# A change to a kernel

A Trainium2 kernel in Tile. Each change is traced through the code before it is run; then its result is given, and at the end why.

## The inputs

From the reference program:

~~~python
D_MODEL = 1024
BATCH = 1
SEQ = 256
DEPTH = 1
CTX_LEN = 256
GRID_W = 64
N_RET_HEADS = 4
RET_QK_DIM = 256
RET_V_DIM = 512
RET_CHUNK = 128
N_MLA_HEADS = 8
MLA_Q_RANK = 384
MLA_KV_RANK = 256
MLA_QK_NOPE = 128
MLA_QK_ROPE = 64
MLA_V_DIM = 128
Q_BLOCK = 128
N_EXPERTS = 32
TOP_K = 4
D_FF_EXPERT = D_MODEL
SWIGLU_LIMIT = 7.0
SWIGLU_ALPHA = 1.702
MOE_BLOCK = 128
ROPE_BASE = 10000.0
EPS = 1e-6
IN_COLS = (2 * N_RET_HEADS * RET_QK_DIM + 2 * N_RET_HEADS * RET_V_DIM
           + MLA_Q_RANK + MLA_KV_RANK + MLA_QK_ROPE + 2 * D_MODEL)
kernel_name = 'hybrid_retention_mla_moe_dit_block'
~~~

The reference program's inputs, by name, type and shape:

~~~text
x: float32 [1, 256, 1024]
c: float32 [1, 1024]
ctx: float32 [1, 256, 1024]
c_ctx: float32 [1024]
norm1_g: float32 [1, 1024]
norm2_g: float32 [1, 1024]
ada_w: float32 [1, 1024, 6144]
ada_b: float32 [1, 6144]
w_in: float32 [1, 1024, 8896]
ret_decay_fwd: float32 [1, 4]
ret_decay_bwd: float32 [1, 4]
mla_q_norm_g: float32 [1, 384]
mla_w_uq: float32 [1, 384, 1536]
mla_kv_norm_g: float32 [1, 256]
mla_w_ukv: float32 [1, 256, 2048]
w_branch_ret: float32 [1, 2048, 1024]
w_branch_mla: float32 [1, 1024, 1024]
w_out: float32 [1, 1024, 1024]
router_w: float32 [1, 1024, 32]
router_b: float32 [1, 32]
exp_w_gu: float32 [1, 32, 1024, 2048]
exp_b_gu: float32 [1, 32, 2048]
exp_w_down: float32 [1, 32, 1024, 1024]
exp_b_down: float32 [1, 32, 1024]
final_norm_g: float32 [1024]
~~~

## The kernel

This version passes the check below. Parts that the changes do not touch are left out, as marked.

~~~python
import math
from contextlib import ExitStack
import numpy as np
import concourse.bass as bass
import concourse.tile as tile
from concourse import mybir
from concourse._compat import with_exitstack
F32 = mybir.dt.float32
F32R = mybir.dt.float32r
BF = mybir.dt.bfloat16
I32 = mybir.dt.int32
AF = mybir.ActivationFunctionType
OP = mybir.AluOpType
# ... lines 14 to 17 left out
TA = 512
KD = D // 128
RH = 4
MH = 8
E = 32
CAP = 64
EG = 2
NBLK = T // CAP
RINGS = 4, 2, 1, 8, 2
WR = 10
AHEAD = 2
# ... lines 29 to 31 left out
C_GR, C_GM = 6848, 7872
# ... lines 33 to 36 left out
def rope_tables():
    def tab(half):
# ... lines 39 to 41 left out
        c = np.stack([np.stack([np.cos(a), np.cos(a)], 1) for a in ang], 1)
        s = np.stack([np.stack([-np.sin(a), np.sin(a)], 1) for a in ang], 1)
# ... lines 44 to 49 left out
def hybrid_block(ctx: ExitStack, tc: tile.TileContext, A, out, dbg=None):
    nc = tc.nc
    dbg = dbg or {}
    def enter(stack, name, bufs=1, **kw):
        return stack.enter_context(tc.tile_pool(name=name, bufs=bufs, **kw))
    def dump(name, ap):
        if name in dbg:
            nc.gpsimd.dma_start(dbg[name], ap)
    cst = enter(ctx, "cst")
    keep = enter(ctx, "keep")
    psum = enter(ctx, "psum", space=PSUM)
    order = ctx.enter_context(ExitStack())
    order.enter_context(tc.manual_schedule(engines={mybir.EngineType.PE}))
    inner = ExitStack()
    inner.enter_context(tc.manual_schedule(engines={mybir.EngineType.Activation, mybir.EngineType.DVE, mybir.EngineType.Pool}))
    def pt_(shape=(128, 512)):
        return psum.tile(list(shape), F32, name="ps", bufs=8)
    front = ExitStack()
# ... lines 68 to 75 stand in the diff
    mla = ExitStack()
    mk = enter(mla, "mk")
    start = ExitStack()
    sp = enter(start, "sp")
    def wtile4():
        return wr.tile([128, 1024], F32, name="w4")
# ... lines 82 to 88 left out
    nc.sync.dma_start(crow[0:8], A["c"].rearrange("o (k p) -> (o k) p", p=128))
    nc.scalar.dma_start(crow[8:16], A["c_ctx"].rearrange("(k p) -> k p", p=128))
    nc.sync.dma_start(adab, A["ada_b"].rearrange("o (r n) -> (o r) n", n=512))
    nc.gpsimd.iota(jp, pattern=[[1, 128]], base=0, channel_multiplier=-1)
    nc.gpsimd.dma_start(grow[0:8], A["norm1_g"].rearrange("o (k p) -> (o k) p", p=128))
    nc.gpsimd.dma_start(grow[8:16], A["norm2_g"].rearrange("o (k p) -> (o k) p", p=128))
    nc.gpsimd.dma_start(grow[16:19], A["mla_q_norm_g"].rearrange("o (k p) -> (o k) p", p=128))
    nc.gpsimd.dma_start(grow[19:21], A["mla_kv_norm_g"].rearrange("o (k p) -> (o k) p", p=128))
    for i, n in enumerate(("ret_decay_fwd", "ret_decay_bwd")):
        src = A[n]
        nc.gpsimd.dma_start(dec[:, i], bass.AP(tensor=src.tensor, offset=src.offset, ap=[[0, 128], [1, RH]]))
    warm = sp.tile([128, 1], F32, name="warm")
# ... lines 101 to 109 stand in the diff
    nc.vector.tensor_scalar(ident, jp, 0.0, None, op0=OP.is_equal)
    upper = cst.tile([128, 128], BF, name="upper")
    nc.vector.tensor_scalar(upper, jp, 0.0, None, op0=OP.is_gt)
    ones = cst.tile([128, 128], BF, name="ones")
    nc.vector.memset(ones, 1.0)
# ... lines 115 to 120 left out
    nc.vector.tensor_tensor(fold, fold, ident[:, 64:96], op=OP.add)
    nc.vector.tensor_tensor(fold, fold, ident[:, 96:128], op=OP.add)
    foldb = cst.tile([128, E], BF, name="foldb")
    nc.vector.tensor_copy(foldb, fold)
    pick = cst.tile([128, 128], F32, name="pick")
# ... lines 126 to 134 stand in the diff
    def transpose(dst, src):
        n = src.shape[0]
        nc.tensor.transpose(dst, src, ident[:n, :n])
    def rsqrt(p, ss, n, mul, name="rs_y"):
        v = p.tile([128, n], F32, name="rs_v")
# ... lines 140 to 146 left out
        nc.vector.tensor_tensor(y.bitcast(I32), magic[:, :n], b, op=OP.subtract)
        for _ in range(3):
# ... lines 149 to 153 left out
            for i in range(n):
                c = slice(i, i + 1)
                nc.vector.scalar_tensor_tensor(t[:, c], y[:, c], w[:, c], y[:, c], op0=OP.mult, op1=OP.mult)
            for i in range(n):
                c = slice(i, i + 1)
# ... lines 159 to 164 left out
    rp = pt_()
# ... lines 166 to 171 left out
    def gain_cols():
        rp = pt_()
# ... lines 174 to 180 left out
    def step(fn, spec=None):
        steps.append((spec, fn))
    def run_steps():
        specs = [s for s, _ in steps if s]
        loads = [[]]
        for s in specs:
# ... lines 187 to 197 stand in the diff
            w, nk, n, raw = loaded[len(ready)]
            if raw:
                ready.append((w,))
            else:
                ready.append([y[:, :nk * n].rearrange("p (k n) -> p k n", k=nk) for y in split(w[:, :nk * n], nk * n)])
        def split_to(n):
            while len(ready) <= at[0]:
                split_next()
            while len(ready) < len(loaded) and sum(len(r) == 2 for r in ready[at[0] + 1:]) < n:
                split_next()
        ahead.append(split_to)
        for spec, fn in steps:
            while len(loaded) < min(at[0] + WR, len(loads) - 1):
                *others, weight = loads[len(loaded)]
                for other in others:
                    other()
                loaded.append(load(*weight))
# ... lines 215 to 223 left out
    def load(src, r0, nk, pieces, raw=False):
        n = sum(p[1] for p in pieces)
        w = wtile4()
        v = w[:, :nk * n].rearrange("p (k n) -> p k n", k=nk)
        o = 0
        if len(pieces) > 1 and len({p[1] for p in pieces}) == 1 and nk == 1:
            (c0, cn), (c1, _) = pieces
# ... lines 231 to 239 left out
    def split(src, n):
        hi = wp.tile([128, 1024], F32R, name="whi")
        lo = wp.tile([128, 1024], F32R, name="wlo")
        nc.scalar.activation(hi[:, :n], src, AF.Copy)
        nc.vector.tensor_tensor(lo[:, :n], src, hi[:, :n].bitcast(F32), op=OP.subtract)
        return hi, lo
    def split_ps(hi, lo, ps):
        nc.scalar.activation(hi, ps, AF.Copy)
        nc.vector.tensor_tensor(lo, ps, hi.bitcast(F32), op=OP.subtract)
    def mm3(ps, a, b, start, stop):
        nc.tensor.matmul(ps, a[0], b[0], start=start, stop=False, skip_group_check=True)
        nc.tensor.matmul(ps, a[0], b[1], start=False, stop=False, skip_group_check=True)
        nc.tensor.matmul(ps, a[1], b[0], start=False, stop=stop, skip_group_check=True)
    B = {}
    def bank(*names, shape=(128, 512)):
        for n in names:
            B[n] = pt_(shape)
    def ada_bias(ps, r):
        nc.tensor.matmul(ps, ident[0:12, r:r + 1].to_broadcast([12, 32]), adab, start=True, stop=False)
    def ada_half(h, ks):
        for k in ks:
# ... lines 261 to 270 left out
            step(f, (A["ada_w"][0], 128 * k, 1, [(512 * h, 512), (1024 + 512 * h, 512)], True))
    def ada_out(h):
        s = slice(64 * h, 64 * h + 64)
        ap0 = B["ap0"]
        nc.vector.tensor_copy(ada0[s, 0:256], ap0[s, 0:256])
        nc.scalar.activation(ada0[s, 256:512], ap0[s, 256:512], AF.Copy)
    def ada_mod(h):
        s = slice(64 * h, 64 * h + 64)
        ps = pt_((128, 4, 2, 32))
        for c in range(4):
            nc.tensor.transpose(ps[:, c].rearrange("p a b -> p (a b)"), ada0[s, 128 * c:128 * c + 128], ident[s, s])
        ks = slice(4 * h, 4 * h + 4)
        nc.vector.scalar_tensor_tensor(mod1[:, 0, :, ks], ps[:, :, 1, 0:2].rearrange("p k r -> p r k"), 1.0,
                                       g1c[:, None, ks].to_broadcast([128, 2, 4]), op0=OP.add, op1=OP.mult)
        nc.vector.tensor_copy(mod1[:, 1, :, ks], ps[:, :, 0, 0:2].rearrange("p k r -> p r k"))
    def ada_step(q, k):
        for i in range(2):
            def f(w, i=i):
# ... lines 289 to 296 left out
                if k == KD - 1 and i == 1:
                    nc.scalar.activation(ada[:, q], B["ada"], AF.Copy)
            step(f, (A["ada_w"][0], 128 * k, 1, [(2048 * (q + 1) + 1024 * i, 1024)], True))
    xT = sp.tile([128, KD, TA], F32, name="xT")
    def norm_rows():
# ... lines 302 to 306 left out
        for t in range(4):
            xt = x0[:, t]
            if t % 2:
                nc.scalar.activation(xt, xt, AF.Copy, scale=r1[:, t:t + 1])
            else:
                nc.vector.tensor_scalar(xt, xt, r1[:, t:t + 1], None, op0=OP.mult)
    def xn_transposes(u):
        for k2 in range(KD // 2):
            ps = pt_((128, 2, 256))
# ... lines 316 to 319 left out
            dst = xT[:, 2 * k2:2 * k2 + 2, 256 * u:256 * u + 256]
            if k2 % 2:
                nc.scalar.activation(dst, ps, AF.Copy)
            else:
                nc.vector.tensor_copy(dst, ps)
    hh = hp.tile([128, KD, TA], F32R, name="hh")
    hl = hp.tile([128, KD, TA], F32R, name="hl")
    def modulate(u, ks):
        for k in ks:
            s = slice(256 * u, 256 * u + 256)
            hf = sp.tile([128, 256], F32, name="hf", bufs=4)
# ... lines 331 to 334 left out
            nc.vector.tensor_tensor(hl[:, k, s], hf, hh[:, k, s].bitcast(F32), op=OP.subtract)
            if "hT" in dbg:
                nc.gpsimd.dma_start(dbg["hT"][:, k, s], hf)
    def project(pieces, jobs, kks, mid=None, at=None):
        for k2 in kks:
            def f(hi, lo, k2=k2):
                for k in range(2):
                    kk = 2 * k2 + k
                    for n, (name, cut, t, a, b, first) in enumerate(jobs):
                        if mid and at == (k, n):
                            mid()
                        s = slice(128 * t, 128 * t + 128)
                        mm3(cut(B[name]), (hh[:, kk, s], hl[:, kk, s]), (hi[:, k, a:b], lo[:, k, a:b]),
                            start=(kk == 0 and first), stop=(kk == KD - 1))
            step(f, (A["w_in"][0], 256 * k2, 2, pieces))
    def whole(p):
        return p
    def project_lat(c0, names, kks=range(4)):
        if kks[0] == 0:
            step(lambda: bank(*names))
        project([(c0, 512)], [(n, whole, t, 0, 512, True) for t, n in enumerate(names)], kks)
    def matmul2(names, wname, r0, c0, src, k0, first, last):
        def f(hi, lo):
            ah, al = src()
            for t in range(2):
                s = slice(128 * t, 128 * t + 128)
                for k in range(2):
                    mm3(B[names[t]], (ah[:, k0 + k, s], al[:, k0 + k, s]), (hi[:, k], lo[:, k]),
                        start=(first and k == 0), stop=(last and k == 1))
        step(f, (A[wname][0], r0, 2, [(c0, 512)]))
# ... lines 365 to 370 left out
    def load_rows(u, name):
        step(None, lambda: nc.sync.dma_start(x0[:, 2 * u:2 * u + 2], A[name].rearrange("o (t p) d -> p (o t) d", p=128)))
    def keep_warm(n):
        for _ in range(n):
# ... lines 375 to 397 left out
    load_rows(1, "ctx")
# ... lines 399 to 418 left out
    step(lambda: ahead.__setitem__(0, AHEAD))
    project_cq(range(2, 4))
    M = {}
    def open_mla():
        dump("mod1", mod1)
# ... lines 424 to 430 stand in the diff
            for p in range(p0, 96, 32):
                r = slice(p, p + 32)
                nc.gpsimd.tensor_tensor(bg[r], bg[r], bgu[r], op=OP.subtract)
                nc.gpsimd.tensor_copy(bgu[r], bg[r])
        start.close()
        M["mp"] = enter(mla, "mp", reuse_waits="tile")
        M["mp2"] = enter(mla, "mp2", 2, reuse_waits="tile")
        mp = M["mp"]
# ... lines 439 to 445 stand in the diff
        return M["mp2"].tile(list(shape), F32, name="t2k", bufs=6)
    def cq_norm():
        open_mla()
        mp = M["mp"]
        sq = mp.tile([128, 2], F32, name="sq")
# ... lines 451 to 453 left out
        rq = rsqrt(mp, sq, 2, 1.0 / 384)
        M["n"] = []
        for t in range(2):
            n = t2k([128, 384])
            nc.vector.tensor_scalar(n, B[PCQ[t]][:, :384], rq[:, t:t + 1], None, op0=OP.mult)
            M["n"].append(n)
    def cq_rows():
        cqh, cql = M["cq"]
        for t in range(2):
            ps = pt_((128, 3, 128))
# ... lines 464 to 466 left out
            nc.vector.tensor_tensor(f, ps, qgc[:, :, None].to_broadcast([128, 3, 128]), op=OP.mult)
            s = slice(128 * t, 128 * t + 128)
            split_ps(cqh[:, :, s], cql[:, :, s], f)
    def ckv_norm():
        mp = M["mp"]
        sk = mp.tile([128, 4], F32, name="sk")
        for t in range(4):
            junk = t2k([128, 512])
# ... lines 475 to 482 stand in the diff
                nc.scalar.activation(n, B[PKV[t]][:, :256], AF.Copy, scale=rk[:, t:t + 1])
            M["n"].append(n)
        kr = t2k([128, 4, 2, 64])
        M["kr"] = kr
        for t in range(4):
            raw = B[PKV[t]][:, 256:320]
            if t < 2:
                xr = raw.rearrange("p (c h f) -> p c h f", c=2, h=2)
                tm = M["mp2"].tile([128, 2, 2, 16], F32, name="krt")
# ... lines 492 to 500 left out
    def ckv_rows():
        ckh, ckl = M["ck"]
        for u in range(2):
            ps = pt_((128, 2, 256))
            for i in range(2):
                for k in range(2):
                    transpose(ps[:, k, 128 * i:128 * i + 128], M["n"][2 * u + i][:, 128 * k:128 * k + 128])
            f = t2k([128, 2, 256])
            nc.vector.tensor_tensor(f, ps, kvgc[:, :, None].to_broadcast([128, 2, 256]), op=OP.mult)
            s = slice(256 * u, 256 * u + 256)
            split_ps(ckh[:, :, s], ckl[:, :, s], f)
# ... lines 512 to 519 stand in the diff
    step(cq_norm)
    project_ckv(range(2, 4))
    step(cq_rows)
    project_lat(C_GM, ("gm0", "gm1"), range(0, 1))
    step(ckv_norm)
    project_lat(C_GM, ("gm0", "gm1"), range(1, 3))
    step(ckv_rows)
    project_lat(C_GM, ("gm0", "gm1"), range(3, 4))
    step(lambda: gate_mla_out(0))
    sinm4 = sinm.rearrange("p (c h f) -> p c h f", h=2, f=16)
    def q_up(pair):
        def part(hi, lo, ks):
            cqh, cql = M["cq"]
            for i in range(2):
                s = slice(192 * i, 192 * i + 128)
                for k in ks:
                    mm3(B["pq"][:, i], (hi[:, k % 2, s], lo[:, k % 2, s]), (cqh[:, k], cql[:, k]),
                        start=(i + k == 0), stop=(k == 2))
            if ks[-1] == 2:
                qn = M["q", pair] = [M["mp2"].tile([128, 2, 256], F32R, name=n) for n in ("qnh", "qnl")]
                split_ps(qn[0], qn[1], B["pq"])
            for t in range(2):
                s = slice(128 * t, 128 * t + 128)
                for k in ks:
                    b = [w[:, k % 2].rearrange("p (i n) -> p i n", i=2)[:, :, 128:192] for w in (hi, lo)]
                    mm3(B["pr"][:, t], (cqh[:, k, s], cql[:, k, s]), b, start=(t + k == 0), stop=(k == 2))
# ... lines 546 to 549 left out
        def f2(hi, lo):
            part(hi, lo, (2,))
            pr = B["pr"]
            prf = pr.rearrange("p a b c -> p (a b c)")
            pr4 = prf.rearrange("p (c h f) -> p c h f", h=2, f=16)
            ta = M["mp"].tile([128, 256], F32, name="ta")
            tb = M["mp"].tile([128, 8, 2, 16], F32, name="tb")
# ... lines 557 to 573 stand in the diff
            ckh, ckl = M["ck"]
            kn = []
            for i in range(2):
                pk = pt_()
# ... lines 578 to 588 stand in the diff
                    t = 2 * u + j
                    s = slice(128 * t, 128 * t + 128)
# ... lines 591 to 597 stand in the diff
        qnh, qnl = M["q", pair]
        M["pe"] = {}
        for t in range(2):
            s = slice(128 * t, 128 * t + 128)
            pss = [pt_(), pt_()]
# ... lines 603 to 610 stand in the diff
                nc.vector.tensor_reduce(st[:, 0:1], psc, axis=AX.X, op=OP.max)
                nc.vector.tensor_scalar(st[:, 1:2], st[:, 0:1], -MLA_SCALE, None, op0=OP.mult)
                pe = t2k([128, TA])
                nc.scalar.activation(pe, psc, AF.Exp, bias=st[:, 1:2], scale=MLA_SCALE, accum_out=st[:, 2:3])
                M["pe"][t, i] = pe, st
# ... lines 616 to 640 stand in the diff
                nc.vector.tensor_copy(z, po[:, :256])
                nc.gpsimd.dma_start(dbg["mT"][:, head], z)
    q_up(0)
    npair = MH // 2
    for pair in range(npair):
        kv_up(pair)
        if pair == 0:
            step(q_rot)
        step(lambda pair=pair: scores(pair))
        if pair + 1 < npair:
# ... lines 651 to 661 stand in the diff
    nlgb = ls[:, 2, 1]
    def log_decay():
        ma = M["mp"].tile([128, 4, 2, RH], F32, name="ma")
        ts, tt = nc.gpsimd.tensor_scalar, nc.gpsimd.tensor_tensor
        ts(ma[:, 2], dec, 0.0, None, op0=OP.min)
        ts(ma[:, 3], dec, 0.0, None, op0=OP.max)
        tt(ma[:, 0], ma[:, 2], ma[:, 3], op=OP.subtract)
# ... lines 669 to 671 left out
        tt(ma[:, 1], ma[:, 1], ma[:, 2], op=OP.mult)
        tt(ma[:, 2], ma[:, 1], ma[:, 1], op=OP.mult)
        ts(ma[:, 3], ma[:, 2], 1.0 / 17, 1.0 / 15, op0=OP.mult, op1=OP.add)
        for c in (13, 11, 9, 7, 5, 3, 1):
            tt(ma[:, 3], ma[:, 3], ma[:, 2], op=OP.mult)
            ts(ma[:, 3], ma[:, 3], 1.0 / c, None, op0=OP.add)
        tt(ma[:, 3], ma[:, 3], ma[:, 1], op=OP.mult)
        ts(ma[:, 3], ma[:, 3], -2.0, None, op0=OP.mult)
        ts(ma[:, 0], dec, 0.0, None, op0=OP.min)
        tt(lg, ma[:, 0], ma[:, 3], op=OP.add)
        ts(lg256, lg, 256.0, None, op0=OP.mult)
        ts(ls[:, 2], lg, -1.0, None, op0=OP.mult)
        dump("lg", lg)
    step(log_decay)
    def branch_mla_out(c):
        cs = slice(512 * c, 512 * c + 512)
# ... lines 688 to 690 left out
    for c in range(2):
        step(lambda: bank("bm0", "bm1"))
        for k2 in range(4):
            matmul2(("bm0", "bm1"), "w_branch_mla", 256 * k2, 512 * c, lambda: M["mT"], 2 * k2, k2 == 0, k2 == 3)
        step(lambda c=c: branch_mla_out(c))
    ret, ret_early = ExitStack(), ExitStack()
    rows_pool = ExitStack()
# ... lines 698 to 706 stand in the diff
    def rows_back(ks):
        for k in ks:
            for dst, srct in zip(R["ht"], (hh, hl)):
                ps = pt_((128, 4, 128))
                for t in range(4):
                    transpose(ps[:, t], srct[:, k, 128 * t:128 * t + 128].bitcast(F32))
                if srct is hh:
                    nc.scalar.activation(dst[:, :, 128 * k:128 * k + 128], ps, AF.Copy)
                else:
                    nc.vector.tensor_copy(dst[:, :, 128 * k:128 * k + 128], ps)
    def r_rows():
        rh = R["qp"].tile([128, 4, 256], F32R, name="ath")
        rl = R["qp"].tile([128, 4, 256], F32R, name="atl")
        for t in range(2):
            ps = pt_((128, 4, 128))
            for j in range(4):
                transpose(ps[:, j], R["r"][t][:, 128 * j:128 * j + 128])
            s = slice(128 * t, 128 * t + 128)
            split_ps(rh[:, :, s], rl[:, :, s], ps)
        R["rr"] = rh, rl
    def branch(h, c, done):
        def f():
            bank("pb0", "pb1")
            if h == c == 0:
                R["acc"] = R["qp"].tile([128, 2, D], F32, name="acc_r")
# ... lines 732 to 738 left out
    def add_branch(h):
        def f(c, t, dst, ps):
            if h == 0:
                nc.scalar.activation(dst, ps, AF.Copy)
            else:
# ... lines 744 to 750 stand in the diff
        nc.gpsimd.tensor_scalar(dl[:, 0:2], diff, 0.0, lf, op0=OP.max, op1=OP.mult)
        nc.gpsimd.tensor_scalar(de, diff, 0.0, nlgb[:, h:h + 1], op0=OP.min, op1=OP.mult)
        nc.gpsimd.tensor_tensor(dl[:, 0:2], dl[:, 0:2], de, op=OP.add)
        nc.scalar.activation(dl[:, 2:4], diff, AF.Exp, scale=lf, bias=lg256[:, 0, h:h + 1])
        de2 = qp2.tile([128, 2, 256], F32, name="tg")
        nc.scalar.activation(de2, diff, AF.Exp, scale=nlgb[:, h:h + 1], bias=lg256[:, 1, h:h + 1])
        nc.scalar.activation(dl[:, 0:2], dl[:, 0:2], AF.Exp)
        nc.gpsimd.tensor_tensor(dl[:, 2:4], dl[:, 2:4], de2, op=OP.add)
        R["dl"] = dl
    def rotate():
        R["ra"] = []
# ... lines 762 to 772 stand in the diff
            nc.vector.tensor_tensor(ra, ra, rb.rearrange("p q c h f -> p q (c h f)"), op=OP.add)
            R["ra"].append(ra)
        kc = R["qp"].tile([128, 2, 512], F32, name="sg")[:, :, 0:256]
# ... lines 776 to 793 stand in the diff
        atl = R["qp"].tile([128, 4, 256], F32R, name="atl")
        qkT, kcT = R["qkT"], R["kcT"]
# ... lines 796 to 804 stand in the diff
            split_ps(ath[:, us], atl[:, us], af)
        R["at"] = ath, atl
    def gate_out():
        sg = R["qp"].tile([128, 2, 512], F32, name="sg")
        for t in range(2):
            pg = B[("pg0", "pg1")[t]]
            tg = R["qp2"].tile([128, 512], F32, name="tg")
# ... lines 812 to 814 left out
    def against_rows(q):
        ath, atl = R["at"]
        hth, htl = R["ht"]
        pgt = pt_((128, 2, 256))
        for i in range(2):
            ds_ = slice(256 * q + 128 * i, 256 * q + 128 * i + 128)
            for j in range(4):
                mm3(pgt[:, i], (hth[:, j, ds_], htl[:, j, ds_]), (ath[:, j], atl[:, j]),
                    start=(j == 0), stop=(j == 3))
        gth = R["qe2"].tile([128, 2, 256], F32R, name="gth")
        gtl = R["qe2"].tile([128, 2, 256], F32R, name="gtl")
        split_ps(gth, gtl, pgt)
        R["gt", q] = gth, gtl
    def values(h, q):
        matmul2(("po0", "po1"), "w_in", 256 * q, C_RV + 512 * h, lambda: R["gt", q], 0, q == 0, q == 3)
    def ret_norm(h):
        so = R["qp"].tile([128, 2], F32, name="so")
        for t in range(2):
            junk = R["qp2"].tile([128, 512], F32, name="tg")
            nc.scalar.activation(junk, B[("po0", "po1")[t]], AF.Square, accum_out=so[:, t:t + 1])
        ro = rsqrt(R["qp"], so, 2, 1.0 / 512)
        nc.vector.tensor_scalar(ro, ro, 0.5, None, op0=OP.mult)
        R["r"] = []
        for t in range(2):
            r = R["qp2"].tile([128, 512], F32, name="r")
# ... lines 840 to 843 left out
            R["r"].append(r)
    def gate_ret_out(c):
        for t in range(2):
            g = R["qp2"].tile([128, 512], F32, name="tg")
            nc.scalar.activation(g, B[("pg0", "pg1")[t]], AF.Tanh, scale=0.5)
            a = R["acc"][:, t, 512 * c:512 * c + 512]
            m = M["acc"][:, t, 512 * c:512 * c + 512]
            nc.vector.scalar_tensor_tensor(a, g, 1.0, a, op0=OP.add, op1=OP.mult)
            nc.vector.tensor_tensor(m, m, a, op=OP.add)
# ... lines 853 to 872 stand in the diff
            branch(h - 1, 0, add_branch(h - 1))
            step(qk_rows)
            branch(h - 1, 1, add_branch(h - 1))
        ada_step(1, 2 * h)
        step(ret_scores)
        ada_step(1, 2 * h + 1)
        project_lat(C_RG + 512 * h, ("pg0", "pg1"))
        step(gate_out)
        if h == RH - 1:
            for c in range(2):
                project_lat(C_GR + 512 * c, ("pg0", "pg1"))
# ... lines 884 to 895 left out
        step(lambda h=h: ret_norm(h))
    def merge(c, t, dst, ps):
        m = M["acc"][:, t, 512 * c:512 * c + 512]
        nc.vector.scalar_tensor_tensor(dst, dst, 1.0, ps, op0=OP.add, op1=OP.mult)
        nc.vector.tensor_tensor(m, m, dst, op=OP.add)
    step(lambda: close_early())
    step(lambda: gates())
    step(r_rows)
    step(lambda: router_weights())
# ... lines 905 to 912 stand in the diff
        w = wtile()
        nc.sync.dma_start(w, wgu[128 * k:128 * k + 128])
        return w
    def load_down(wdn, j):
        w = wtile()
# ... lines 918 to 921 left out
    todo = [(f, A[name][0, e], i) for e in range(E)
            for f, name, n in ((load_gu, "exp_w_gu", 8), (load_down, "exp_w_down", 4)) for i in range(n)]
    def fetch():
        f, src, i = todo.pop(0)
        fetched.append(f(src, i))
# ... lines 927 to 933 left out
    def wtile():
        r = slots[nring[0] % len(slots)]
# ... lines 936 to 938 left out
    tmps = ExitStack()
    def open_late():
        rows_pool.close()
        hps.close()
        late = O["late"] = enter(ctx, "late", side="right", reuse_waits="tile")
        O["x"] = late.tile([128, 2, D], F32, name="x")
        nc.gpsimd.dma_start(O["x"], A["x"].rearrange("o (t p) d -> p (o t) d", p=128))
        O["rw"] = late.tile([128, KD, E], F32, name="rw")
        nc.gpsimd.dma_start(O["rw"], A["router_w"][0].rearrange("(k p) e -> p k e", p=128))
        O["rbias"] = late.tile([128, E], F32, name="rbias")
        src = A["router_b"]
# ... lines 950 to 952 left out
        O["gate1"] = late.tile([128, D], F32, name="xg", bufs=2)
        O["xl"] = late.tile([128, 2, D], F32R, name="xl")
        add_ring(RINGS[0], side="right")
    def close_early():
        ret_early.close()
# ... lines 958 to 964 stand in the diff
        O["m"] = [tmp.tile([128, KD, T], F32R, name=n) for n in ("mh", "ml")]
    def gates():
        mod2, rw, rbias = O["mod2"], O["rw"], O["rbias"]
        for i in range(2):
            s = slice(32 * i, 32 * i + 32)
            ps = pt_()
            nc.tensor.matmul(ps, pick[s], ada[s, 0], start=True, stop=True)
            nc.scalar.activation(O["gate1"][:, 512 * i:512 * i + 512], ps, AF.Copy)
        ps = pt_()
        for i in range(2):
            s = slice(32 * (2 + i), 32 * (2 + i) + 32)
            nc.tensor.matmul(ps[64 * i:64 * i + 64], pick[s, 0:64], ada[s, 1], start=True, stop=True)
        nc.scalar.activation(O["gate2"], ps, AF.Copy)
        for q in (1, 0):
            pc = pt_((128, 4, 4, 32))
# ... lines 980 to 987 left out
    def router_weights():
        mod2, rw, rbias = O["mod2"], O["rw"], O["rbias"]
        ps = pt_()
        for k in range(KD):
            nc.tensor.matmul(ps[:, :E], mod2[:, 1, k:k + 1].to_broadcast([128, 128]), rw[:, k],
                             start=(k == 0), stop=(k == KD - 1))
        nc.vector.tensor_tensor(rbias, rbias, ps[:, :E], op=OP.add)
        nc.vector.tensor_tensor(rw, rw, mod2[:, 0][:, :, None].to_broadcast([128, KD, E]), op=OP.mult)
    def merged_rows(q):
        mh, ml = O["m"]
        for k2 in range(2 * q, 2 * q + 2):
            ps = pt_((128, 2, 256))
# ... lines 1000 to 1003 left out
            o = slice(2 * k2, 2 * k2 + 2)
            nc.scalar.activation(mh[:, o], ps, AF.Copy, scale=0.5)
            nc.vector.scalar_tensor_tensor(ml[:, o], ps, 0.5, mh[:, o].bitcast(F32), op0=OP.mult, op1=OP.subtract)
# ... lines 1007 to 1010 left out
    def residual(c):
        x, tmp = O["x"], O["tmp"]
        cs = slice(512 * c, 512 * c + 512)
        for t in range(2):
            ty = tmp.tile([128, 512], F32, name="ty", bufs=2)
            nc.vector.tensor_tensor(ty, B[("y%d0" % c, "y%d1" % c)[t]], O["gate1"][:, cs], op=OP.mult)
            nc.vector.tensor_tensor(x[:, t, cs], x[:, t, cs], ty, op=OP.add)
    def x2_rows(c):
        x, tmp = O["x"], O["tmp"]
        cs = slice(512 * c, 512 * c + 512)
# ... lines 1021 to 1027 left out
        for t in range(2):
            ps = pt_((128, 4, 128))
            for j in range(4):
                transpose(ps[:, j], x[:, t, cs][:, 128 * j:128 * j + 128])
            dst = tmp.tile([128, 4, 128], F32, name="x2T", bufs=4)
            nc.scalar.activation(dst, ps, AF.Copy)
            O["x2T", c, t] = dst
        for t in range(2):
            xh, xl = O["xs"]
            nc.scalar.activation(xh[:, t, cs], x[:, t, cs], AF.Copy)
            nc.gpsimd.tensor_tensor(xl[:, t, cs], x[:, t, cs], xh[:, t, cs].bitcast(F32), op=OP.subtract)
    def router(c):
        for t in range(2):
            for j in range(4):
                nc.tensor.matmul(B["lg"][:, t], O["x2T", c, t][:, j], O["rw"][:, 4 * c + j],
                                 start=(c + t + j == 0), stop=(c == 1 and j == 3), skip_group_check=True)
# ... lines 1044 to 1051 left out
    matmul2(("y10", "y11"), "w_out", 512, 512, lambda: O["m"], 4, False, False)
    step(lambda: x2_rows(0))
    matmul2(("y10", "y11"), "w_out", 768, 512, lambda: O["m"], 6, False, True)
    step(lambda: router(0))
    step(lambda: residual(1))
    step(lambda: x2_rows(1))
# ... lines 1058 to 1064 stand in the diff
        shp = [128, 2, ne, CAP]
        nc.vector.tensor_tensor(oh[:, :, :ne], pos[:, :, :, None].to_broadcast(shp),
                                slot[:, None, None, :].to_broadcast(shp), op=OP.is_equal)
    s2s = late.tile([128, 2], F32, name="s2s")
    nc.vector.tensor_reduce(s2s, O["s2"], axis=AX.X, op=OP.add)
    r2 = rsqrt(late, s2s, 2, 1.0 / D, "r2")
# ... lines 1071 to 1073 left out
    dump("lgt", lgt)
    xh, xl = O["xs"]
    def gu_bias(esel):
        g_, u_ = pt_(), pt_()
        halves = [(g_, 0, 0), (g_, 1, 512), (u_, 0, 1024), (u_, 1, 1536)]
        for ps, h, c in halves:
            nc.tensor.matmul(ps[64 * h:64 * h + 64], esel.to_broadcast([128, CAP]), bgu[:, c:c + 512],
                             start=True, stop=False, skip_group_check=True)
# ... lines 1082 to 1093 left out
    v4 = m8[:, :, 3:4].to_broadcast([128, 2, E])
# ... lines 1095 to 1101 left out
    pp = pt_((128, 3, E))
# ... lines 1103 to 1124 left out
    for i in range(2):
        nc.vector.tensor_tensor(gate[:, :, i, 0:E], ex, zs[:, :, None].to_broadcast([128, 2, E]), op=OP.mult)
    gt1 = gate[:, :, 0, 0:E]
    dump("gate", gt1)
# ... lines 1129 to 1132 left out
    tmps.close()
    xp = enter(ctx, "xp", side="right", reuse_waits="tile")
    xp2 = enter(ctx, "xp2", 2, side="right", reuse_waits="tile")
    add_ring(RINGS[4])
    def slot_scale(oh, ne):
        w = ne * CAP
        ps = pt_()
        for t in range(2):
            nc.tensor.matmul(ps[:, :w], r2[:, t:t + 1].to_broadcast([128, 128]),
                             oh[:, t, :ne].rearrange("p e s -> p (e s)").bitcast(F32), start=(t == 0), stop=(t == 1))
        rb = xp.tile([128, EG * CAP], F32, name="rb")
        nc.scalar.activation(rb[:, :w], ps[:, :w], AF.Copy)
        return rb
    def gather(oh, rb, xg, k4, ne):
        w = ne * CAP
        ps = pt_((128, 4, EG * CAP))
        for t in range(2):
            rhs = oh[:, t, :ne].rearrange("p e s -> p (e s)")
            for part in (xh, xl):
                for i in range(4):
                    ks = slice(512 * k4 + 128 * i, 512 * k4 + 128 * i + 128)
                    nc.tensor.matmul(ps[:, i, :w], part[:, t, ks], rhs, start=(t == 0 and part is xh and i == 0),
                                     stop=(t == 1 and part is xl), skip_group_check=True)
        n = xg[:, 4 * k4:4 * k4 + 4, :w]
        nc.vector.tensor_tensor(n, ps[:, :, :w], rb[:, None, :w].to_broadcast([128, 4, w]), op=OP.mult)
# ... lines 1158 to 1165 left out
    def xg_tile():
        return late.tile([128, KD, EG * CAP], F32, name="xg", bufs=2)
    def slot_rows(oh, ne):
        ct = xp.tile([128, EG, T], F32, name="ct")
        ps = pt_((128, EG, T))
# ... lines 1171 to 1175 left out
        nc.scalar.activation(ct[:, :ne], ps[:, :ne], AF.Copy)
        return ct
    def combine(ys, ct, g=None, done=None):
        for t in range(2):
            pss = [pt_(), pt_()]
            for h in range(2):
                nc.tensor.matmul(pss[h], ct[64 * h:64 * h + 64, 128 * t:128 * t + 128], ys[64 * h:64 * h + 64],
                                 start=True, stop=True)
            for h in range(2):
                a = x[:, t, 512 * h:512 * h + 512]
                if g is None:
                    nc.vector.tensor_tensor(a, a, pss[h], op=OP.add)
                else:
                    nc.vector.scalar_tensor_tensor(a, pss[h], g[:, t:t + 1], a, op0=OP.mult, op1=OP.add)
            if done:
                done(t)
    def gate_up(wgu, halves, xg, i):
        sl = slice(CAP * i, CAP * i + CAP)
        g_, u_ = halves[0][0], halves[2][0]
        for k in range(KD):
            w = take(load_gu, wgu, k)
            for ps, h, c in halves:
                nc.tensor.matmul(ps[64 * h:64 * h + 64], xg[:, k, sl], w[:, c:c + 512],
                                 start=False, stop=(k == KD - 1), skip_group_check=True)
# ... lines 1200 to 1208 left out
    def down(wdn, up):
        ps = pt_((128, 4, 128))
# ... lines 1211 to 1213 left out
        nc.scalar.activation(hT, ps, AF.Copy, scale=0.5)
        py = pt_()
# ... lines 1216 to 1224 left out
        nc.vector.tensor_tensor(ys, py, gate2, op=OP.mult)
# ... lines 1226 to 1229 left out
    rb = slot_scale(oh, EG)
    xg = xg_tile()
    for k4 in range(KD // 4):
        gather(oh, rb, xg, k4, EG)
    inner.close()
    bdn = xp.tile([128, 512], F32, name="ys")
    nc.gpsimd.memset(bdn, 0.0)
    for h in range(2):
        nc.gpsimd.dma_start(bdn[64 * h:64 * h + E], A["exp_b_down"][0, :, 512 * h:512 * h + 512])
    nc.gpsimd.tensor_tensor(bdn, bdn, gate2, op=OP.mult)
    gT = xp.tile([128, EG, T], F32, name="ct")[:, 0]
    ps = pt_()
    for t in range(2):
        transpose(ps[:, 128 * t:128 * t + 128], gate[:, t].rearrange("p a s -> p (a s)"))
    nc.scalar.activation(gT, ps[:, :T], AF.Copy)
# ... lines 1245 to 1263 left out
    def load_fg():
        fg = wtile()[:, :D]
        src = A["final_norm_g"]
        nc.sync.dma_start(fg, bass.AP(tensor=src.tensor, offset=src.offset, ap=[[0, 128], [1, D]]))
        return fg
    def finish(t, fg):
# ... lines 1270 to 1272 left out
        s3s = late.tile([128, 1], F32, name="s3s", bufs=2)
        nc.vector.tensor_reduce(s3s, s3[:, t], axis=AX.X, op=OP.add)
        xf = late.tile([128, D], F32, name="xg", bufs=2)
        nc.gpsimd.tensor_tensor(xf, x[:, t], fg, op=OP.mult)
        r3 = rsqrt(late, s3s, 1, 1.0 / D)
        nc.scalar.activation(xf[:, 0:512], xf[:, 0:512], AF.Copy, scale=r3)
# ... lines 1279 to 1282 left out
    order.close()
    most = nc.values_load(bigi[0:1, 0:1], min_val=0, max_val=T)
    def overflow(b):
        with tc.If(most > b * CAP):
            with tc.For_i(0, E) as e:
# ... lines 1288 to 1295 left out
                rb = slot_scale(oh, 1)
                xg = xg_tile()
                for k4 in range(KD // 4):
                    gather(oh, rb, xg, k4, 1)
                ct = slot_rows(oh, 1)
                up = gate_up(A["exp_w_gu"][0, bass.ds(e, 1)].rearrange("o k n -> (o k) n"), gu_bias(es1), xg, 0)
                ys = down(A["exp_w_down"][0, bass.ds(e, 1)].rearrange("o k n -> (o k) n"), up)
# ... lines 1303 to 1310 left out
_INS = ['x', 'c', 'ctx', 'c_ctx', 'norm1_g', 'norm2_g', 'ada_w', 'ada_b', 'w_in', 'ret_decay_fwd', 'ret_decay_bwd',
        'mla_q_norm_g', 'mla_w_uq', 'mla_kv_norm_g', 'mla_w_ukv', 'w_branch_ret', 'w_branch_mla', 'w_out',
        'router_w', 'router_b', 'exp_w_gu', 'exp_b_gu', 'exp_w_down', 'exp_b_down', 'final_norm_g']
def kernel(**inputs):
# ... lines 1315 to 1318 left out
    for name in _INS + ["tables"]:
        a = rope_tables() if name == "tables" else np.ascontiguousarray(inputs[name])
# ... lines 1321 to 1327 left out
~~~

## The check

Each version is built for the chip and then run in the instruction-level simulator with its race detector on. The run must end, and the outputs must be finite and agree with the reference within bounds. A version can fail by a data race, a semaphore race, a deadlock, NaN or inf, wrong values, a read of memory that it has not written, or a refusal by the build. The simulator fills memory that was never written with NaN and refuses most reads of bytes that still belong to an earlier tile. Tile gives a tile its slot at its first write; tiles of one tag take their slots in the order in which the code first writes them, while other ready work may be reordered; a deadlock over slots is found when the kernel is built. The race detector takes semaphore waits and drains, with what follows from them, as order. Queue order serves between TensorE's matmuls and transposes, except in the row-tile case below; on another engine it does not order a compute instruction's write after an earlier compute instruction's read, whatever the distance. It also counts as data races, when nothing orders them, two engines on one PSUM bank and 32-partition quadrant, reads included; two matmuls from different row tiles of one tiling mode into one bank and quadrant; and two Pool instructions in which different Q7 cores both read or both write the same 16 partitions, the cores being counted from each operand's start partition. A wait on an engine's compute instruction covers its earlier compute instructions. Most reads of SBUF or PSUM bytes last written under another tensor's name are refused, padding included.

## Change 1, to the kernel above

~~~diff
--- before.py
+++ after.py
@@ -68,8 +68,6 @@
     wr = enter(front, "wr", WR)
     wp = enter(front, "wp", AHEAD + 1)
     fk = enter(front, "fk")
-    early = ExitStack()
-    ep = enter(early, "ep")
     accp = enter(ctx, "accp", side="right")
     hps = ExitStack()
     hp = enter(hps, "hp", side="right")
@@ -101,9 +99,6 @@
     nc.vector.memset(warm, 0.0)
     nc.scalar.activation(warm, warm, AF.Tanh)
     tabm = mk.tile([128, 512], F32, name="tabm")
-    tabr = ep.tile([128, 1024], F32, name="tabr")
-    cosr = tabr[:, 0:512].rearrange("p (t n) -> p t n", t=2)
-    sinr = tabr[:, 512:1024].rearrange("p (t n) -> p t n", t=2)
     cosm = tabm[:, 0:256]
     sinm = tabm[:, 256:512]
     ident = cst.tile([128, 128], F32, name="ident")
@@ -126,9 +121,6 @@
     nc.gpsimd.memset(pick, 0.0)
     for g in range(4):
         nc.gpsimd.memset(pick[32 * g:32 * g + 1], 1.0)
-    diff = ep.tile([128, 2, 256], F32, name="diff")
-    nc.gpsimd.iota(diff, pattern=[[-128, 2], [1, 256]], base=0, channel_multiplier=-1,
-                   allow_small_or_imprecise_dtypes=True)
     slot = cst.tile([128, CAP], F32, name="slot")
     nc.gpsimd.iota(slot, pattern=[[1, CAP]], base=0, channel_multiplier=0,
                    allow_small_or_imprecise_dtypes=True)
@@ -187,11 +179,6 @@
             loads[-1].append(s)
             if not callable(s):
                 loads.append([])
-        for _ in range(-(len(loads) - 1) % WR):
-            wtile4()
-        for _ in range(-sum(not callable(s) and len(s) == 4 for s in specs) % (AHEAD + 1)):
-            for name in ("whi", "wlo"):
-                wp.tile([128, 1024], F32R, name=name)
         loaded, ready = [], []
         at = [0]
         def split_next():
@@ -424,7 +411,6 @@
         nc.sync.dma_start(tabm, A["tables"][:, 1024:1536])
         for i in range(3):
             nc.sync.dma_start(bg[32 * i:32 * i + 32], A["exp_b_gu"][0])
-        nc.sync.dma_start(tabr, A["tables"][:, 0:1024])
         nc.gpsimd.memset(bgu, 0.0)
         nc.gpsimd.tensor_copy(bgu[0:96], bg)
         for p0 in (32, 64):
@@ -439,7 +425,8 @@
         M["mT"] = [mp.tile([128, MH, T], F32R, name=n) for n in ("mTh", "mTl")]
         M["cq"] = [mp.tile([128, 3, T], F32R, name=n) for n in ("cqh", "cql")]
         M["ck"] = [mp.tile([128, 2, TA], F32R, name=n) for n in ("ckh", "ckl")]
-        M["krT"] = mp.tile([128, TA], F32, name="krT")
+        M["krh"] = mp.tile([128, TA], F32R, name="krh")
+        M["krl"] = mp.tile([64, TA], F32R, name="krl")
         M["acc"] = accp.tile([128, 2, D], F32, name="acc_m")
     bgu = keep.tile([128, 2 * D], BF, name="bgu")
     def t2k(shape):
@@ -475,8 +462,9 @@
             nc.scalar.activation(junk[:, :256], B[PKV[t]][:, :256], AF.Square, accum_out=sk[:, t:t + 1])
         rk = rsqrt(mp, sk, 4, 1.0 / 256)
         M["n"] = []
+        rows = mp.tile([128, 4, 256], F32, name="pth")
         for t in range(4):
-            n = mp.tile([128, 256], F32, name="kvn", bufs=4)
+            n = rows[:, t]
             if t % 2:
                 nc.vector.tensor_scalar(n, B[PKV[t]][:, :256], rk[:, t:t + 1], None, op0=OP.mult)
             else:
@@ -512,8 +500,8 @@
         ps = pt_()
         for t in range(4):
             transpose(ps[:, 128 * t:128 * t + 128], M["kr"][:, t].rearrange("p a b -> p (a b)"))
-        nc.scalar.activation(M["krT"], ps, AF.Copy)
-        dump("krT", M["krT"])
+        nc.scalar.activation(M["krh"], ps, AF.Copy)
+        nc.vector.tensor_tensor(M["krl"], ps[0:64], M["krh"][0:64].bitcast(F32), op=OP.subtract)
     def gate_mla_out(c):
         for t in range(2):
             nc.scalar.activation(M["acc"][:, t, 512 * c:512 * c + 512], B[("gm0", "gm1")[t]], AF.Tanh, scale=0.5)
@@ -557,17 +545,22 @@
             nc.vector.tensor_tensor(ta, prf, cosm, op=OP.mult)
             for h in range(2):
                 nc.vector.tensor_tensor(tb[:, :, h], pr4[:, :, 1 - h], sinm4[:, :, h], op=OP.mult)
-            nc.vector.tensor_tensor(ta, ta, tb.rearrange("p a b c -> p (a b c)"), op=OP.add)
-            M["ta"] = ta
+            tt = M["mp"].tile([128, 4, 2, 64], F32, name="tt")
+            for d in range(2):
+                (nc.gpsimd if pair and d else nc.vector).tensor_tensor(
+                    tt[:, :, d], ta.rearrange("p (c n) -> p c n", c=4),
+                    tb.rearrange("p (c a) b f -> p c (a b f)", c=4), op=OP.add)
+            M["tt"] = tt
         c = [(384 * pair, 384)]
         step(f01, (A["mla_w_uq"][0], 0, 2, c))
         step(f2, (A["mla_w_uq"][0], 256, 1, c))
     def q_rot():
-        ps = pt_()
-        for t in range(2):
-            transpose(ps[:, 128 * t:128 * t + 128], M["ta"][:, 128 * t:128 * t + 128])
-        qr = M["mp2"].tile([128, 256], F32, name="qr")
-        nc.vector.tensor_copy(qr, ps[:, :256])
+        ps = pt_((128, 4, 128))
+        for c in range(4):
+            transpose(ps[:, c], M["tt"][:, c].rearrange("p d n -> p (d n)"))
+        qr = M["mp2"].tile([128, 4, 128], F32R, name="qr")
+        nc.scalar.activation(qr, ps, AF.Copy)
+        nc.vector.tensor_tensor(qr[64:128], ps[64:128], qr[64:128].bitcast(F32), op=OP.subtract)
         M["qr"] = qr
     def kv_up(pair):
         def f(*wkv):
@@ -578,11 +571,10 @@
                 for k in range(2):
                     s = slice(256 * i, 256 * i + 128)
                     mm3(pk, (wkv[0][:, k, s], wkv[1][:, k, s]), (ckh[:, k], ckl[:, k]), start=(k == 0), stop=(k == 1))
-                knh = M["mp2"].tile([128, TA], F32R, name="knh")
-                knl = M["mp2"].tile([128, TA], F32R, name="knl")
-                split_ps(knh, knl, pk)
-                kn.append((knh, knl))
-            v = M["mp"].tile([128, 4, 256], F32, name="mv")
+                w = M["mp2"].tile([128, 2, TA], F32R, name="kn")
+                split_ps(w[:, 0], w[:, 1], pk)
+                kn.append((w[:, 0], w[:, 1]))
+            v = [M["mp"].tile([128, 4, 256], F32R, name=n) for n in ("mvh", "mvl")]
             for u in range(2):
                 pv = pt_((128, 2, 2, 128))
                 for j in range(2):
@@ -591,7 +583,8 @@
                     for k in range(2):
                         b = [w[:, k].rearrange("p (i n) -> p i n", i=2)[:, :, 128:256] for w in wkv]
                         mm3(pv[:, j], (ckh[:, k, s], ckl[:, k, s]), b, start=(k == 0), stop=(k == 1))
-                nc.scalar.activation(v[:, 2 * u:2 * u + 2], pv.rearrange("p t i n -> p t (i n)"), AF.Copy)
+                us = slice(2 * u, 2 * u + 2)
+                split_ps(v[0][:, us], v[1][:, us], pv.rearrange("p t i n -> p t (i n)"))
             M["kn"], M["v"] = kn, v
         step(f, (A["mla_w_ukv"][0], 0, 2, [(512 * pair, 512)]))
     def scores(pair):
@@ -603,8 +596,9 @@
             for i in range(2):
                 mm3(pss[i], (qnh[:, i, s], qnl[:, i, s]), M["kn"][i], start=True, stop=False)
             for i in range(2):
-                nc.tensor.matmul(pss[i], M["qr"][64 * i:64 * i + 64, s], M["krT"][64 * i:64 * i + 64],
-                                 start=False, stop=True, skip_group_check=True)
+                q = M["qr"][:, 2 * t + i]
+                nc.tensor.matmul(pss[i], q, M["krh"], start=False, stop=False, skip_group_check=True)
+                nc.tensor.matmul(pss[i], q[0:64], M["krl"], start=False, stop=True, skip_group_check=True)
             for i in range(2):
                 psc = pss[i]
                 st = M["mp2"].tile([128, 4], F32, name="smx", bufs=4)
@@ -616,25 +610,25 @@
         for pe, st in M["pe"].values():
             nc.vector.reciprocal(st[:, 3:4], st[:, 2:3])
             nc.vector.tensor_scalar(pe, pe, st[:, 3:4], None, op0=OP.mult)
-    def attend(pair):
-        mTh, mTl = M["mT"]
-        pts = [M["mp2"].tile([128, 4, 256], F32, name="pt") for _ in range(2)]
+    def attend_rows():
+        pts = M["pts"] = [[M["mp"].tile([128, 4, 256], F32R, name=n) for n in ("pth", "ptl")],
+               [M["mp2"].tile([128, 4, 256], F32R, name="kn") for _ in range(2)]]
         for i in range(2):
             for t in range(2):
                 ps = pt_((128, 4, 128))
                 for j in range(4):
                     transpose(ps[:, j], M["pe"][t, i][0][:, 128 * j:128 * j + 128])
-                dst = pts[i][:, :, 128 * t:128 * t + 128]
-                if t:
-                    nc.vector.tensor_copy(dst, ps)
-                else:
-                    nc.scalar.activation(dst, ps, AF.Copy)
+                s = slice(128 * t, 128 * t + 128)
+                split_ps(pts[i][0][:, :, s], pts[i][1][:, :, s], ps)
+    def attend(pair):
+        mTh, mTl = M["mT"]
+        pts = M["pts"]
         for i in range(2):
             head = 2 * pair + i
             po = pt_()
             for j in range(4):
-                nc.tensor.matmul(po[:, :256], M["v"][:, j, 128 * i:128 * i + 128], pts[i][:, j],
-                                 start=(j == 0), stop=(j == 3))
+                mm3(po[:, :256], [w[:, j, 128 * i:128 * i + 128] for w in M["v"]], [w[:, j] for w in pts[i]],
+                    start=(j == 0), stop=(j == 3))
             split_ps(mTh[:, head], mTl[:, head], po[:, :256])
             if "mT" in dbg:
                 z = t2k([128, 256])
@@ -651,11 +645,12 @@
             q_up(pair + 1)
         for k in range(2):
             ada_step(0, 2 * pair + k)
+        if pair + 1 == npair:
+            project_lat(C_GM + 512, ("gm0", "gm1"))
+            step(lambda: gate_mla_out(1))
+        step(attend_rows)
         if pair + 1 < npair:
             step(q_rot)
-        else:
-            project_lat(C_GM + 512, ("gm0", "gm1"))
-            step(lambda: gate_mla_out(1))
         step(lambda pair=pair: attend(pair))
     ls = keep.tile([128, 3, 2, RH], F32, name="ls")
     lg, lg256 = ls[:, 0], ls[:, 1]
@@ -698,9 +693,16 @@
     R = {}
     def open_ret():
         mla.close()
+        qp = R["qp"] = enter(ret, "qp", reuse_waits="tile")
+        tabr = qp.tile([128, 1024], F32, name="tabr")
+        nc.sync.dma_start(tabr, A["tables"][:, 0:1024])
+        R["cos"] = tabr[:, 0:512].rearrange("p (t n) -> p t n", t=2)
+        R["sin"] = tabr[:, 512:1024].rearrange("p (t n) -> p t n", t=2)
+        diff = R["diff"] = qp.tile([128, 2, 256], F32, name="diff")
+        nc.gpsimd.iota(diff, pattern=[[-128, 2], [1, 256]], base=0, channel_multiplier=-1,
+                       allow_small_or_imprecise_dtypes=True)
         htp = enter(rows_pool, "htp", side="right", reuse_waits="tile")
         R["ht"] = [htp.tile([128, 4, D], F32R, name=n) for n in ("hth", "htl")]
-        R["qp"] = enter(ret, "qp", reuse_waits="tile")
         R["qp2"] = enter(ret, "qp2", 2, reuse_waits="tile")
         R["qe"] = enter(ret_early, "qe", reuse_waits="tile")
         R["qe2"] = enter(ret_early, "qe2", 2, reuse_waits="tile")
@@ -744,7 +746,7 @@
                 nc.vector.tensor_tensor(dst, dst, ps, op=OP.add)
         return f
     def decay_masks(h):
-        qp, qp2 = R["qp"], R["qp2"]
+        qp, qp2, diff = R["qp"], R["qp2"], R["diff"]
         dl = qp.tile([128, 4, 256], F32, name="dl")
         de = qp2.tile([128, 2, 256], F32, name="tg")
         lf, lb = lg[:, 0, h:h + 1], lg[:, 1, h:h + 1]
@@ -762,11 +764,11 @@
         for t in range(2):
             f = B[("qk0", "qk1")[t]]
             f5 = f.rearrange("p (q c h f) -> p q c h f", q=2, c=2, h=2)
-            s4 = sinr[:, t].rearrange("p (c h f) -> p c h f", c=2, h=2)
+            s4 = R["sin"][:, t].rearrange("p (c h f) -> p c h f", c=2, h=2)
             ra = R["qe2"].tile([128, 2, 256], F32, name="ra")
             rb = R["qe"].tile([128, 2, 2, 2, 64], F32, name="rb")
             nc.vector.tensor_tensor(ra, f.rearrange("p (q n) -> p q n", q=2),
-                                    cosr[:, t][:, None].to_broadcast([128, 2, 256]), op=OP.mult)
+                                    R["cos"][:, t][:, None].to_broadcast([128, 2, 256]), op=OP.mult)
             for i in range(2):
                 nc.vector.tensor_tensor(rb[:, :, :, i], f5[:, :, :, 1 - i],
                                         s4[:, :, i][:, None].to_broadcast([128, 2, 2, 64]), op=OP.mult)
@@ -776,18 +778,19 @@
         nc.scalar.activation(kc, B["ck"], AF.Copy)
         R["kc"] = kc
     def qk_rows():
-        qkT = R["qe"].tile([128, 4, 256], F32, name="qkT")
-        kcT = R["qe"].tile([128, 2, 256], F32, name="kcT")
+        qkT = [R["qe"].tile([128, 4, 256], F32R, name=n) for n in ("qkh", "qkl")]
+        kcT = [R["qe"].tile([128, 2, 256], F32R, name=n) for n in ("kch", "kcl")]
         for t in range(2):
             ps = pt_((128, 4, 128))
             for j in range(4):
                 transpose(ps[:, j], R["ra"][t].rearrange("p q n -> p (q n)")[:, 128 * j:128 * j + 128])
-            nc.scalar.activation(qkT[:, :, 128 * t:128 * t + 128], ps, AF.Copy)
+            s = slice(128 * t, 128 * t + 128)
+            split_ps(qkT[0][:, :, s], qkT[1][:, :, s], ps)
         ps = pt_((128, 2, 256))
         for t in range(2):
             for j in range(2):
                 transpose(ps[:, j, 128 * t:128 * t + 128], R["kc"][:, t, 128 * j:128 * j + 128])
-        nc.scalar.activation(kcT, ps, AF.Copy)
+        split_ps(kcT[0], kcT[1], ps)
         R["qkT"], R["kcT"] = qkT, kcT
     def ret_scores():
         ath = R["qp"].tile([128, 4, 256], F32R, name="ath")
@@ -796,9 +799,10 @@
         for u in range(2):
             pss = pt_((128, 2, 256))
             for j in range(2):
+                s = slice(128 * j, 128 * j + 128)
                 for d in range(2):
-                    lhs = (qkT[:, 2 + d] if u == 0 else kcT[:, d])[:, 128 * j:128 * j + 128]
-                    nc.tensor.matmul(pss[:, j], lhs, qkT[:, d], start=(d == 0), stop=(d == 1))
+                    lhs = [w[:, 2 + d, s] for w in qkT] if u == 0 else [w[:, d, s] for w in kcT]
+                    mm3(pss[:, j], lhs, [w[:, d] for w in qkT], start=(d == 0), stop=(d == 1))
             af = R["qe2"].tile([128, 2, 256], F32, name="ra")
             us = slice(2 * u, 2 * u + 2)
             nc.vector.scalar_tensor_tensor(af, pss, 1.0 / 16, R["dl"][:, us], op0=OP.mult, op1=OP.mult)
@@ -853,20 +857,22 @@
             nc.gpsimd.tensor_copy(a, g)
     step(open_ret)
     for h in range(RH):
-        step(lambda h=h: decay_masks(h))
         step(lambda: (bank("qk0", "qk1"), bank("ck", shape=(128, 2, 256))))
         def qk(kks):
             project([(256 * h, 256), (C_RK + 256 * h, 256)],
                     [("qk0", whole, 0, 0, 512, True), ("qk1", whole, 1, 0, 512, True),
                      ("ck", lambda p: p[:, 0], 2, 256, 512, True), ("ck", lambda p: p[:, 1], 3, 256, 512, False)], kks)
         if h == 0:
-            qk(range(4))
+            qk(range(0, 2))
+            step(lambda h=h: decay_masks(h))
+            qk(range(2, 4))
             step(rotate)
             step(lambda: rows_back(range(6)))
             step(qk_rows)
             step(lambda: rows_back(range(6, KD)))
         else:
             qk(range(0, 2))
+            step(lambda h=h: decay_masks(h))
             step(r_rows)
             qk(range(2, 4))
             step(rotate)
@@ -905,8 +911,9 @@
     branch(RH - 1, 0, merge)
     branch(RH - 1, 1, merge)
     slots = []
-    def add_ring(n, **kw):
-        slots.extend([enter(ctx, f"ring{len(slots)}", n, reuse_waits="tile", **kw)] * n)
+    def add_ring(n, order=None, **kw):
+        new = [enter(ctx, f"ring{len(slots) + i}", reuse_waits="tile", **kw) for i in range(n)]
+        slots.extend(new[i] for i in order or range(n))
         for _ in range(n):
             fetch()
     def load_gu(wgu, k):
@@ -958,7 +965,6 @@
         add_ring(RINGS[1], side="right")
     def open_out():
         ret.close()
-        early.close()
         dump("merged", M["acc"])
         add_ring(RINGS[2], side="right")
         tmp = O["tmp"] = enter(tmps, "tmp", side="right", reuse_waits="tile")
@@ -1058,7 +1064,7 @@
     step(lambda: router(1))
     run_steps()
     front.close()
-    add_ring(RINGS[3])
+    add_ring(RINGS[3], (3, 0, 1, 4, 2, 5, 6, 7))
     late, tmp, x, gate2, mod2, rw, rbias = (O[n] for n in ("late", "tmp", "x", "gate2", "mod2", "rw", "rbias"))
     dump("x2", x)
     def one_hot(oh, pos, ne):
~~~

### Trace

**Step 1. Inventory.**
- Pool `ep` (`tabr`, `diff`) goes. So do the unwritten `wtile4`/`whi`/`wlo` padding tiles and the early `tabr` load.
- `krT` becomes `krh` [128,512] and `krl` [64,512]. The `kvn` tiles become one `pth` tile.
- `q_up` fills `tt` [128,4,2,64]. `q_rot` transposes four chunks into `qr` [128,4,128] F32R.
- `kv_up`: tag `kn` [128,2,512] replaces `knh`/`knl`, and `mvh`/`mvl` replace `mv`.
- `scores`: two F32R matmuls for the rope part.
- `attend_rows` is split from `attend`, with `pth`/`ptl` and two `kn` tiles.
- `open_ret`: `qp` is entered first, with `tabr`, `diff`, a sync DMA and an iota.
- `decay_masks` moves after `qk(0,2)`. `qkT`/`kcT` become high/low pairs through `mm3`.
- `add_ring` makes n pools of one buffer. `early.close()` goes, and the last large ring gets an order.

**Step 2. Rope algebra.** `ta` holds four chunks of 64, c = 2t+i. `tb` [128,8,2,16] viewed as `p c (a b f)` gives 2·2·16 = 64, which matches `tt[:, :, d]`. A transposed chunk has the rotated values on rows 0-63 and again on 64-127. ACT writes the high part everywhere; then `qr[64:128]` becomes ps − high. `q`·`krh` gives (qh+ql)·kh, since `kr` [128,4,2,64] is also doubled (the old code read `krT[64*i:...]` for both heads), and `q[0:64]`·`krl` adds qh·kl. First read is (t=0,i=0) chunk 0, a middle one (0,1) chunk 1, last (1,1) chunk 3. The algebra is sound.

**Step 3. Operand legality there.** Does Pool touch PSUM in `(nc.gpsimd if pair and d else nc.vector)`? Its inputs `ta`, `tb` and output `tt` are all in SBUF. The DVE subtractions have one PSUM input each, and their operands start at partition 0 or 64 alike. Every new F32R matmul operand is written as F32R. `krl` is written on 64 partitions and read on 64. Both K=64 matmuls of a bank use rows 0-63, so no two different row tiles of one mode meet in a bank.

**Step 4. Tag `kn`, two slots.** Pair 0: `kv_up` fills both and `scores` reads both for t=0,1. `attend_rows` then writes `pts[1][0]` and `pts[1][1]` after those reads, and `attend` reads them. Pair 1's `kv_up` comes after `attend(0)`; pair 3 ends the same way. Each wait is for an instruction earlier in traced order, and ACT, DVE, Pool and PE are manually scheduled. No cycle forms.

**Step 5. Tags `pth`, `mvh`, `tt`.** `rows` is last read in `ckv_rows`, before the first `attend_rows`. `attend_rows(1)` follows `attend(0)`. `mvh`/`mvl` are rewritten in `kv_up(1)`, after `attend(0)`. `tt` for pair 1 is written after `q_rot` of pair 0. `attend_rows` covers keys j=0..3 and query halves t=0,1, so all 1024 elements are written before `attend` reads them.

**Step 6. `diff` and `tabr` in `open_ret`.** Are they written before use? `step(open_ret)` precedes `decay_masks` and `rotate`, which take them through `R`. They land on old MLA bytes with `reuse_waits="tile"`. The sync DMA waits for MLA readers whose weights are loaded earlier in the code (`at[0] + WR`), so it does not block them.

**Step 7. `qk_rows`, `ret_scores`.** `lhs` is a two-element list and the right side is `[w[:, d] for w in qkT]`, which `mm3` accepts. d=0 starts and d=1 stops, for j=0,1 separately as before. `dl` of head h−1 is read before head h's `decay_masks`.

**Step 8. Rings.** The comprehension names its pools before `extend`, so names are distinct. The counts 4, 2, 1, 8, 2 give 17 slots as before, and (3,0,1,4,2,5,6,7) is a permutation. The parameter `order` hides the stack only inside the function. The padding tiles were never written, so they held no slot.

**Step 9. Space in the MLA phase.** mp: `krl` +2048, `kvn` −4096, `pth`/`ptl` +8192, `tt` +2048, `mv` +4096, which is +12288. mp2: `pt` −8192, `qr` +2048, which is −6144. `ep` is −6144. The net is 0, so this phase fits as before.

**Step 10. Space in the retention phase.** Here `ep` only moves into `qp`, while `qe` gains 4096 (`qkl`) and 2048 (`kcl`): +6144. Does that fit? The live pools per partition:
- `wr` 10·4096 = 40960; `wp` 2·3·4096 = 24576.
- `hh`, `hl` 32768; `hth`, `htl` 32768; `acc_m` 8192.
- `qp`: `ath`, `atl` 8192; `acc_r` 8192; `sg` 4096; `dl` 4096; `tabr` 4096; `diff` 2048; sum 30720.
- `qp2`: `tg` 4096, `r` 4096; sum 8192.
- `qe`: `rb` 2048, `qkh`/`qkl` 8192, `kch`/`kcl` 4096; sum 14336.
- `qe2`: `ra` 4096, `gth` 4096, `gtl` 4096; sum 12288.

Subtotal 204800. `front` closes only after `run_steps`, and `hps` and `rows_pool` close in `open_late`, so all are live together.

**Step 11. The remainder.** `bgu` is 2048 bf16 = 4096. `ada[:, q]` takes a full 512-column bank for q=0,1 and is multiplied with F32 `pick` in `gates`, so it is 4096; its allocation line is left out, but its life spans this phase. `ident` 512, `upper` 256, `ones` 256, `foldb` 64, `pick` 512, `slot` 256, `ls` 96. That is 10144, total 214944. The Trainium skill's SBUF page puts usable space at about 208 KiB, 212992 bytes. The sum is 1952 bytes over before `fk`, `mod1` and the norm scratch. The earlier version summed to 208800 and fitted.

**Step 12. Doubt about the limit.** The setup lines in `kernel` are left out, so a smaller descriptor scratch cannot be excluded. The zero net in step 9 agrees with a budget near 208 KiB, as the MLA phase already stands at about 202.6 KiB from printed tiles.

**Step 13. Weighing.** Steps 2 to 8 show no race, stale read or wrong algebra. The riskiest new access, `kn` reuse in `attend_rows`, is closed by its position after `scores`. The space sum is met first, at build time and on every schedule. The forecast is that the build finds no room for the retention pools, with the exact limit the main uncertainty.

Verdict before the run: the build refuses it (chance of passing: 36 in 100).

### Result

The version was refused by the build.

~~~text
ValueError: Not enough space for pool "qe2" with 12 kb per partition, max_allocated=0 in MemoryType.SB. There was 6.34375 kb per partition left
  Pool allocated at kernel.py:54
  line 1331, in kernel: hybrid_block(tc, aps, out)
~~~

## Trying a fix

Step 10 found it: its +6144 in `qe` leaves 6.34375 kb for `qe2`, which asks 12 kb, so 5.65625 kb are missing. Put `kch`/`kcl` on the idle `gth`/`gtl` slots (4 kb) and `rb` on the equally large scratch tag `tg` (2 kb).

~~~diff
--- before.py
+++ after.py
@@ -767,5 +767,5 @@
             s4 = R["sin"][:, t].rearrange("p (c h f) -> p c h f", c=2, h=2)
             ra = R["qe2"].tile([128, 2, 256], F32, name="ra")
-            rb = R["qe"].tile([128, 2, 2, 2, 64], F32, name="rb")
+            rb = R["qp2"].tile([128, 2, 2, 2, 64], F32, name="tg")
             nc.vector.tensor_tensor(ra, f.rearrange("p (q n) -> p q n", q=2),
                                     R["cos"][:, t][:, None].to_broadcast([128, 2, 256]), op=OP.mult)
@@ -780,5 +780,5 @@
     def qk_rows():
         qkT = [R["qe"].tile([128, 4, 256], F32R, name=n) for n in ("qkh", "qkl")]
-        kcT = [R["qe"].tile([128, 2, 256], F32R, name=n) for n in ("kch", "kcl")]
+        kcT = [R["qe2"].tile([128, 2, 256], F32R, name=n) for n in ("gth", "gtl")]
         for t in range(2):
             ps = pt_((128, 4, 128))
~~~

`qe` shrinks from 14 to 8 kb and no tag grows, so 12.34375 kb stand free for 12. `kcT` is last read in `ret_scores`, before `against_rows` needs both slots again; `rb` ends within `rotate`, like every other `tg`. All new waits point backwards. The margin is only 0.34375 kb, and a later fault hidden by the refusal remains possible. Chance of passing: 77 in 100.

The patched version passed the check.

The run confirms that the build finds room and that the check passes; the patched version was not run on a chip. The patch cures the fault and keeps every high and low part. It gives up some freedom: `rb` now waits for the Pool and ACT scratch of `decay_masks`. That all new waits point backwards partly rests on left-out lines, 884 to 895. Neither hunk was tested alone, and either alone frees less than 5.65625 kb.

## Why change 1 failed

Pools that are live together must fit together; the message names `qe2` as the pool that no longer found room. Before the change the single `qkT` and `kcT` kept `qe` at 8192 bytes, which left `qe2` 0.34375 KiB to spare. Moving `tabr` and `diff` costs this phase nothing, since `ep` held the same 6144 bytes until `open_out`.

The trace in hindsight. The forecast was right. Step 10 decided it, in a phase where `front`, `hps` and `rows_pool` are still open; step 11 carried the sum over the limit. The sums 204800, 10144 and 214944 recount correctly. Step 3 has a slip: it speaks of two K=64 matmuls in a bank, but in `scores` each `pss[i]` takes one, `q[0:64]` with `krl`, since `q` with `krh` spans 128 rows. Step 11's "1952 bytes over" was stated before `fk`, `mod1` and scratch; the message shows 5792 bytes missing, so about 3840 more lie in unlisted tiles, padding or the exact limit. Step 11 rested on a left-out line for `ada`, and step 12's "about 202.6 KiB" is given without its addition. On step 12's doubt, the runs show that the limit is not loose enough for the unpatched version. The refused run did not test steps 2 to 8 in the simulator, as no program was built. The patched version did run with those lines in place, except that the patch moved `rb` and the `kcT` pair to other tags, and its pass agrees with their finding of no race, stale read or wrong algebra.

To carry over. When a change splits tiles into high and low parts, add up in bytes every pool live together in each phase, not only the phase whose sum was rebalanced; here the MLA phase netted zero while `qe` grew by 6 KiB.
